# A change to a kernel

A Trainium2 kernel in raw Bass. Each change is traced through the code before it is run; then its result is given, and at the end why.

## The inputs

From the reference program:

~~~python
D_MODEL = 1024
BATCH = 1
SEQ = 1024
DEPTH = 1
DEC_BATCH = 8
DEC_SEQ = 4
PAST_LEN = 4096
PAGE_SIZE = 128
HEAD_DIM = 64
A_HEADS = 4
A_QK = 2 * HEAD_DIM
A_VDIM = 2 * HEAD_DIM
A_WIDTH = A_HEADS * A_VDIM
B_HEADS = 8
B_WIDTH = B_HEADS * HEAD_DIM
MIX_WIDTH = A_WIDTH + B_WIDTH
DILATIONS = ((128, 1), (512, 4), (2048, 16))
B_WINDOW = 2048
COL_SPLITS = (A_HEADS * A_QK, A_HEADS * A_QK, A_WIDTH, B_WIDTH, B_WIDTH, B_WIDTH)
IN_COLS = 2 * A_HEADS * A_QK + A_WIDTH + 3 * B_WIDTH
Q_BLOCK = 128
PEER_HEADS = 8
N_KEYS = 128
N_EXPERTS = N_KEYS * N_KEYS
PEER_TOPK = 16
D_KEY = 128
PEER_BLOCK = 128
RMS_EPS = 1e-6
NEG_INF = -1e30
kernel_name = 'hymba_diffattn_dilated_peer_step'
_drawn_inputs = setup_inputs
def setup_inputs(seed: int = 0) -> dict:
    key = jax.random.key(seed)
    ks = jax.random.split(key, 24)
    f32 = jnp.float32
    n_pages = PAST_LEN // PAGE_SIZE
    n_used = DEC_BATCH * n_pages
    n_phys = n_used + max(1, n_used // 4)
    buf = min(B_WINDOW, PAST_LEN)
    def nrm(k, shape, scale):
        return jax.random.normal(k, shape, f32) * scale
    def gain(k, n):
        return 1.0 + nrm(k, (DEPTH, n), 0.05)
    page_table = jax.random.permutation(ks[4], n_phys)[:n_used].reshape(DEC_BATCH, n_pages).astype(jnp.int32)
    return {
        'x_prompt': nrm(ks[0], (BATCH, SEQ, D_MODEL), 1.0),
        'x_sample': nrm(ks[1], (DEC_BATCH, DEC_SEQ, D_MODEL), 1.0),
        'cache_a_k': nrm(ks[2], (DEPTH, n_phys, PAGE_SIZE, A_HEADS, A_QK), 1.0),
        'cache_a_v': nrm(ks[3], (DEPTH, n_phys, PAGE_SIZE, A_HEADS, A_VDIM), 1.0),
        'page_table': page_table,
        'state_b_k': nrm(ks[5], (DEPTH, DEC_BATCH, buf, B_HEADS, HEAD_DIM), 1.0),
        'state_b_v': nrm(ks[6], (DEPTH, DEC_BATCH, buf, B_HEADS, HEAD_DIM), 1.0),
        'norm1_g': gain(ks[7], D_MODEL),
        'w_in': nrm(ks[8], (DEPTH, D_MODEL, IN_COLS), D_MODEL ** -0.5),
        'qnorm_a': gain(ks[9], HEAD_DIM),
        'knorm_a': gain(ks[10], HEAD_DIM),
        'lambda_q1': nrm(ks[11], (DEPTH, HEAD_DIM), 0.1),
        'lambda_k1': nrm(ks[12], (DEPTH, HEAD_DIM), 0.1),
        'lambda_q2': nrm(ks[13], (DEPTH, HEAD_DIM), 0.1),
        'lambda_k2': nrm(ks[14], (DEPTH, HEAD_DIM), 0.1),
        'subln_g': gain(ks[15], A_VDIM),
        'qnorm_b': gain(ks[16], HEAD_DIM),
        'knorm_b': gain(ks[17], HEAD_DIM),
        'w_out': nrm(ks[18], (DEPTH, MIX_WIDTH, D_MODEL), MIX_WIDTH ** -0.5),
        'norm2_g': gain(ks[19], D_MODEL),
        'peer_wq': nrm(ks[20], (DEPTH, D_MODEL, PEER_HEADS * D_KEY), D_MODEL ** -0.5),
        'peer_subkeys': nrm(ks[21], (DEPTH, PEER_HEADS, 2, N_KEYS, D_KEY // 2), (D_KEY // 2) ** -0.5),
        'peer_u': nrm(ks[22], (DEPTH, N_EXPERTS, D_MODEL), D_MODEL ** -0.5),
        'peer_v': nrm(ks[23], (DEPTH, N_EXPERTS, D_MODEL), 0.25),
    }
def setup_inputs(seed=0):
    import zlib
    import numpy as np
    out = dict(_drawn_inputs(seed))
    spreads = {}
    factors = {'qnorm_b': 4.096}
    for name, (base, spread) in spreads.items():
        noise = np.random.default_rng([zlib.crc32(name.encode()), seed]).standard_normal(out[name].shape)
        drawn = base * np.exp(spread * noise) if base else spread * noise
        out[name] = __import__('jax').numpy.asarray(drawn.astype(out[name].dtype))
    for name, factor in factors.items():
        out[name] = (out[name] * factor).astype(out[name].dtype)
    return out
~~~

## The kernel

This version passes the check below. Parts that the changes do not touch are left out, as marked.

~~~python
from contextlib import ExitStack
import numpy as np
import concourse.bass as bass
from concourse import mybir
F32 = mybir.dt.float32
F32R = mybir.dt.float32r
BF16 = mybir.dt.bfloat16
I32 = mybir.dt.int32
U32 = mybir.dt.uint32
ALU = mybir.AluOpType
ACT = mybir.ActivationFunctionType
AX_X = mybir.AxisListType.X
P = 128
D = 1024
KD = D // P
SEQ = 1024
DB, DQ = 8, 4
NS = DB * DQ
NT = SEQ + NS
TILES = -(-NT // P)
TP = TILES * P
COLS = 3072
SEG = 512
NSEG = COLS // SEG
HD = 64
EPS = 1e-6
NEG = -1e30
# ... lines 28 to 33 stand in the diff
    if not isinstance(value, int) or value > 0:
        eng.wait_ge(sem, value)
def turns(eng, n, body):
    body(0)
    if n > 1:
        with eng.Fori(1, n) as i:
            body(i)
# ... lines 41 to 59 left out
def project(nc, io, sems, ident, bank):
    with ExitStack() as ctx:
        def sb(name, shape, dt=F32):
            return ctx.enter_context(nc.sbuf_tensor(name, shape, dt))
        KH = KD // 2
        w_raw = sb("w_raw", [P, 2, KH, SEG])
        w = [[sb(f"w_{part}{r}", [P, 2, KH, SEG], F32R) for part in ("hi", "lo")] for r in range(2)]
        xn = sb("xn_T", [P, KD, TP])
        x = [[sb(f"x_{part}{r}", [P, KD, P], F32R) for part in ("hi", "lo")] for r in range(3)]
# ... lines 69 to 74 left out
        qkT = [sb(f"qk_T{r}", [P, 4, P]) for r in range(3)]
# ... lines 76 to 87 left out
        x_loaded = [sems(f"x_loaded{r}") for r in range(2)]
# ... lines 89 to 91 left out
        x_hi, x_lo = sems("x_hi_ready"), sems("x_lo_ready")
# ... lines 93 to 99 left out
        QK, K, V = (0, 1, 3, 4), (1, 4), (2, 5)
# ... lines 101 to 113 left out
        def tiles(eng, c, body, between=lambda half: None):
# ... lines 115 to 149 left out
                def store(m, slot):
                    r = ds(tile(m, slot) * P, P)
                    if c in V:
                        sp.wait_ge(h_ready, step(c, m, slot) + 1)
                        sp.dma_start(io["va" if c == 2 else "vb"][r, :], h[slot][:, :]).then_inc(h_stored[slot], 16)
                    else:
                        sp.wait_ge(qkT_ready, nth(c, m, slot) + 1)
                        if c in K:
                            sp.dma_start(io["ka" if c == 1 else "kb"][r, :], hn[slot][:, :]).then_inc(hn_stored[slot], 16)
                        at = 4 * QK.index(c)
                        sp.dma_start(io["qkT"][at:at + 4, :, r].rearrange("b p t -> p b t"), qkT[slot][:, :, :]).then_inc(qkT_stored[slot], 16)
# ... lines 161 to 181 left out
            def products(c, m, slot):
                pe.wait_ge(x_lo, step(c, m, slot) + 1)
                since(pe, h_ready, step(c, m, slot) - 1)
                for k in range(KD):
                    if k % KH == 0:
                        pe.wait_ge(w_lo, 2 * c + k // KH + 1)
                    for a, b in ((0, 0), (0, 1), (1, 0)):
                        ins = nc.tensor.matmul(bank[:, slot, :], x[slot][a][:, k, :], w[c % 2][b][:, k // KH, k % KH, :],
                                               start=(k == 0 and a == b), stop=(k == KD - 1 and a == 1))
                ins.then_inc(made, 1)
# ... lines 192 to 201 left out
                def body(m, slot):
                    products(c, m, slot)
                    t = to_prepare(c, m, slot, 2)
                    if t is not None:
                        transpose_x(t)
                    last = before(c, m, slot)
                    if last and last[0] in QK:
                        transpose_qk(*last)
# ... lines 210 to 260 left out
                def body(m, slot):
                    split_x(c, m, slot)
                    last = before(c, m, slot)
                    if last and last[0] in QK:
                        norm_qk(*last)
                    t = to_prepare(c, m, slot, 1)
                    if t is not None:
                        gain_xT(t)
                    t = to_prepare(c, m, slot, 2)
                    if t is not None:
                        scale_x(t, t % 2)
# ... lines 272 to 326 left out
QT = SEQ // P
NB = 2
def lambda_column(nc, io, sems, out):
    with ExitStack() as ctx:
        def sb(name, shape):
            return ctx.enter_context(nc.sbuf_tensor(name, shape, F32))
        lams = sb("lams", [P, 2, 2, HD])
        prod = sb("lam_prod", [P, 2, HD])
        dots = sb("lam_dots", [P, 2])
# ... lines 336 to 361 left out
def attend_prompt(nc, io, sems, ident, bank, neg_lam, mixer):
    a = mixer == "a"
    with ExitStack() as ctx:
        def sb(name, shape, dt=F32):
            return ctx.enter_context(nc.sbuf_tensor(f"{name}_{mixer}", shape, dt))
        def sem(name):
            return sems(f"{name}_{mixer}")
        MW = 1 if a else 2
# ... lines 370 to 382 left out
        gate = sb("gate", [P, 2 * NB * QT])
        loaded = [sem(f"pr_loaded{u}") for u in range(NB)]
# ... lines 385 to 388 left out
        step = sem("pr_step")
        w_ready = sem("w_ready")
        wT_in_psum = sem("wT_in_psum")
        wT_ready = sem("wT_ready")
# ... lines 393 to 398 stand in the diff
        TURN_GROUPS = NB * MW * sum(GROUPS)
        first_q, first_k = (0, 4) if a else (8, 12)
        v_rows = io["va"] if a else io["vb"]
# ... lines 402 to 405 left out
        def _(sp):
            sp.wait_ge(zeroed, 2 * NB)
            def load(turn, u):
                qt = io["qkT"][ds(turn * NB + (first_q + u), 1), :, 0:SEQ]
                for m in range(2):
                    half = slice(m * HD, (m + 1) * HD)
# ... lines 412 to 418 left out
            def store(turn, n):
                u, i = n // QT, n % QT
                sp.wait_ge(o_ready, turn * TURN_TILES + (n + 1))
                sp.dma_start(io["mix"][i * P:(i + 1) * P, ds(turn * (NB * P) + ((0 if a else SEG) + u * P), P)],
                             o[:, n % 2, :]).then_inc(o_stored[n % 2], 16)
            def turn_of(turn):
                for n in range(TURN_TILES):
                    store(turn, n)
                    if n % QT == QT - 1:
                        load(turn + 1, n // QT)
# ... lines 429 to 436 left out
        def _(pool):
# ... lines 438 to 443 stand in the diff
                u, i = n // QT, n % QT
                for m in range(2):
                    since(pe, s_biased, turn * (2 * TURN_TILES) + max(0, 2 * n + m - 1))
                    for c in range(0, (i + 1) * P, 512):
                        width = min(512, (i + 1) * P - c)
# ... lines 449 to 466 left out
            def weigh_values(turn, n):
                u, i = n // QT, n % QT
                since(pe, o_ready, turn * TURN_TILES + max(0, n - 1))
                width = P // MW
# ... lines 471 to 568 left out
            def turn_of(turn):
                exps(turn, 0)
                for n in range(TURN_TILES):
                    take_weights_T(turn, n)
                    if n + 1 < TURN_TILES:
                        exps(turn, n + 1)
            turns(act, TURNS, turn_of)
PR = P // 4
def attend_sample(nc, io, sems, ident, bank, neg_lam, mixer):
    a = mixer == "a"
    with ExitStack() as ctx:
        def sb(name, shape, dt=F32):
            return ctx.enter_context(nc.sbuf_tensor(f"{name}_s{mixer}", shape, dt))
        def sem(name):
            return sems(f"{name}_s{mixer}")
# ... lines 584 to 590 left out
        width = SEG // heads
# ... lines 592 to 611 left out
        coef = sb("coef", [P, 1])
# ... lines 613 to 615 left out
        gate = sb("gate", [P, C + 1])
# ... lines 617 to 684 left out
            def store(b):
                pool.wait_ge(o_ready, b + 1)
                pool.dma_start(io["mix"][ds(b * DQ + SEQ, DQ), (0 if a else SEG):(SEG if a else D)], o[:, :]).then_inc(o_stored, 16)
# ... lines 688 to 759 left out
            def turn_of(b):
                for c in range(C):
                    scores(b + 1, c)
                    if c == LAG - 1:
                        transpose_exps(b)
                    if c >= LAG:
                        values(b, c - LAG)
                for c in range(C - LAG, C):
                    values(b, c)
                fold(b)
# ... lines 770 to 823 left out
            def turn_of(b):
                scale_output(b)
                blocks(b + 1)
                for c in range(C + 1):
                    bias_scores(b + 1, c)
                take_output(b)
# ... lines 830 to 850 left out
            def turn_of(b):
                take_exps_T(b)
                exps(b + 1)
            turns(act, DB - 1, turn_of)
            take_exps_T(DB - 1)
PH = 8
TOPK = 16
PICKS = PH * TOPK
def mix_and_route(nc, io, sems, ident, bank):
    with ExitStack() as ctx:
        def sb(name, shape, dt=F32):
            return ctx.enter_context(nc.sbuf_tensor(name, shape, dt))
# ... lines 863 to 865 left out
        iota = sb("iota_sb", [P, P])
# ... lines 867 to 879 left out
        hT = sb("h_T", [P, KD, P])
        xr = sb("h_scaled", [P, D])
        x2T = sb("x2_T", [P, KD, P])
# ... lines 883 to 886 left out
        at = sb("best_at", [P, 2 * PH, TOPK], U32)
# ... lines 888 to 898 left out
        picks = sb("picks", [P, 3, PH, TOPK])
        picksT = sb("picks_T", [P, 3, TP])
        gate = sb("gate4", [P, 24])
# ... lines 902 to 905 left out
        x_loaded = sems("x4_loaded")
# ... lines 907 to 935 left out
        picks_ready = sems("picks_ready")
# ... lines 937 to 942 stand in the diff
            sp.dma_start(g2T[:, :], io["g2"]).then_inc(consts_loaded, 16)
            sp.dma_start(subln[:, :], io["subln"]).then_inc(consts_loaded, 16)
            sp.wait_ge(zeroed, 1)
            for c in range(2):
                half = slice(c * HD, (c + 1) * HD)
# ... lines 948 to 953 left out
            def turn_of(t):
                sp.wait_ge(mT_in_psum, t * 2 + 2)
                sp.dma_start(m_rows[:, :], io["mix"][ds(t * P + P, P), :]).then_inc(m_loaded, 16)
                sp.wait_ge(h_ready, t + 1)
                sp.wait_ge(hT_ready, t * 2 + 2)
                sp.wait_ge(x2T_ready, t * 2 + 2)
# ... lines 960 to 965 stand in the diff
            sp.dma_start(io["x2T"][:, :, (TILES - 1) * P:TP].rearrange("k p t -> p k t"), x2T[:, :, :]).then_inc(x2T_stored, 16)
            sp.wait_ge(x2T_stored, 16 * TILES)
            sp.dma_start(io["hT"][:, :, (TILES - 1) * P:TP].rearrange("k p t -> p k t"), hT[:, :, :]).then_inc(hT_stored, 16)
            for n, cols in ((TILES - 1, slice(0, TP - P)), (TILES, slice(TP - P, TP))):
                sp.wait_ge(picksT_ready, n)
# ... lines 971 to 976 stand in the diff
# ... lines 977 to 1033 left out
        def _(act):
# ... lines 1035 to 1042 left out
            def front(t):
                for b in range(2):
                    act.wait_ge(mT_in_psum, t * 2 + b + 1)
                    dst = mT[:, 4 * b:4 * b + 4, :].rearrange("p k t -> p (k t)")
# ... lines 1047 to 1052 left out
                act.wait_ge(hss_ready, t + 1)
# ... lines 1054 to 1059 stand in the diff
                    act.wait_ge(hT_in_psum, t * 2 + b + 1)
                    nc.scalar.copy(hT[:, 4 * b:4 * b + 4, :].rearrange("p k t -> p (k t)"), bank[:, b, :]).then_inc(hT_ready, 1)
# ... lines 1062 to 1090 left out
            def turn_of(t):
                front(t + 1)
                selection(t)
# ... lines 1094 to 1107 left out
        def _(dve):
            S_STEPS = 18
            def norm_mixed(t):
# ... lines 1111 to 1113 left out
                m4 = m_rows[:, 0:SEG].rearrange("p (h e) -> p h e", h=4)
                nc.vector.tensor_tensor(m4, m4, orstd[:, :].unsqueeze(2).broadcast_to([P, 4, P]), ALU.mult).then_inc(m_ready, 1)
            def add_residual(t):
# ... lines 1117 to 1122 stand in the diff
                nc.vector.reciprocal(hrstd[:, :], hstd[:, :]).then_inc(hrstd_ready, 1)
            def top16(n, src, rest, vals, idx, s, t, last_read):
# ... lines 1125 to 1127 left out
                for half in range(2):
                    part = slice(8 * half, 8 * half + 8)
# ... lines 1130 to 1145 left out
            def selection(t, s):
# ... lines 1147 to 1166 left out
                dve.wait_ge(s_step, now())
# ... lines 1168 to 1173 stand in the diff
                        onehot[c][:, :, :, :], side_f[:, c, :, :].unsqueeze(3).broadcast_to([P, PH, TOPK, TOPK]),
                        iota[:, 0:TOPK].unsqueeze(1).unsqueeze(1).broadcast_to([P, PH, TOPK, TOPK]),
                        ALU.is_equal).then_inc(place_equal, 1)
# ... lines 1177 to 1200 left out
            def turn_of(t):
                norm_mixed(t + 1)
                parts = iter((None, add_residual, invert_norm))
                for _ in selection(t, Steps()):
                    part = next(parts, None)
                    if part:
                        part(t + 1)
            turns(dve, TILES - 1, turn_of)
            for _ in selection(TILES - 1, Steps()):
                pass
# ... lines 1211 to 1228 stand in the diff
        gated_ready = sems("gated_ready")
# ... lines 1230 to 1340 stand in the diff
        h_loaded = sems("h5_loaded")
# ... lines 1342 to 1344 left out
        gelu_done = sems("gelu_done")
        weighed = sems("weighed")
        coef_hi, coef_lo = sems("coef_hi_ready"), sems("coef_lo_ready")
# ... lines 1348 to 1354 stand in the diff
            a_part(0, 0)
# ... lines 1356 to 1368 left out
        def _(sp):
            def load_gates(n, i):
                full = io["gates"][:, 0:PIECES * P * HALF].rearrange("p (q i t) -> p q (i t)", q=PIECES, i=P)
                sp.dma_start(g[n][:, 0:PIECES * HALF].rearrange("p (q t) -> p q t", q=PIECES),
                             full[:, :, ds(i * HALF, HALF)]).then_inc(g_loaded[n], 16)
                sp.dma_start(g[n][:, PIECES * HALF:], io["gates"][:, ds(i * REST + PIECES * P * HALF, REST)]).then_inc(g_loaded[n], 16)
            sp.dma_start(u_raw[0][:, :], io["u"][0, :, :]).then_inc(u_loaded[0], 16)
# ... lines 1376 to 1382 stand in the diff
                    if isinstance(s, int) and i == P - 1:
# ... lines 1384 to 1388 left out
            def load_v(s, r):
                if isinstance(s, int) and s == SUPER - 1:
                    return
                for j in range(BLK):
                    sp.wait_ge(v_lo, s * BLK + (j + 1))
                    sp.dma_start(v_raw[j][:, :], io["v"][:, ds(s * BLK + (BLK + j), 1), :].rearrange("p a d -> p (a d)")).then_inc(v_loaded[j], 16)
            pipeline(sp, load, load_v)
# ... lines 1396 to 1417 stand in the diff
                for j in range(BLK):
                    pe.wait_ge(u_hi, s * BLK + (j + 1))
                    pe.wait_ge(u_lo, s * BLK + (j + 1))
                    for c in range(TC):
                        n = j * TC + c
# ... lines 1423 to 1429 stand in the diff
            def outputs(s, r):
                pe.wait_ge(coef_lo, s * BLK + BLK)
                pe.wait_ge(v_lo, s * BLK + BLK)
# ... lines 1433 to 1443 left out
        def _(act):
            def split_u(i, j):
                act.wait_ge(u_loaded[j], 8 * i + (16 - 8 * j))
                since(act, a_in_psum, (i - 1) * TC)
                nc.scalar.copy(u[j][0][:, :], u_raw[j][:, :]).then_inc(u_hi, 1)
            def split_v(s):
                for j in range(BLK):
# ... lines 1451 to 1456 stand in the diff
                for j in range(BLK):
                    i = s * BLK + j
                    if not (isinstance(s, int) and i == P - 1):
                        split_u(i + 1, (j + 1) % BLK)
                    since(act, coef_lo, i - 1)
# ... lines 1462 to 1468 stand in the diff
        @block.vector
        def _(dve):
            def rest(out, raw, hi, ready):
# ... lines 1472 to 1475 left out
            def split_v(s):
                for j in range(BLK):
                    dve.wait_ge(v_hi, s * BLK + (j + 1))
                    rest(v[j][1][:, :], v_raw[j][:, :], v[j][0][:, :], v_lo)
# ... lines 1480 to 1485 stand in the diff
                for j in range(BLK):
# ... lines 1487 to 1513 stand in the diff
def build(nc, io, phases=9):
    with ExitStack() as ctx:
        bank = ctx.enter_context(nc.psum_tensor("banks", [P, 8, 512], F32))
# ... lines 1517 to 1520 left out
            def sems(name):
                own.append(nc.alloc_semaphore(name=name))
                return own[-1]
# ... lines 1524 to 1534 left out
            phase(attend_sample, ident, bank, neg_lam, "b")
# ... lines 1536 to 1542 stand in the diff
def slopes(n):
    return 2.0 ** (-8.0 * np.arange(1, n + 1) / n)
# ... lines 1545 to 1547 left out
def shape_constants():
# ... lines 1549 to 1553 left out
    new = np.arange(DQ)
# ... lines 1555 to 1577 left out
def lay_out(inp):
# ... lines 1579 to 1584 left out
    rows = state_rows()
    tiles_b = len(rows) // P
    kb = a["state_b_k"][0][:, rows].reshape(DB, tiles_b, P, 4, P)
    vb = a["state_b_v"][0][:, rows].reshape(DB, tiles_b, P, SEG)
    m = {
# ... lines 1590 to 1596 left out
        "cache_v": a["cache_a_v"][0].reshape(n_phys, P, SEG),
        "page_table": a["page_table"].reshape(1, -1),
        "win_k": c(kb.transpose(0, 4, 1, 3, 2)).reshape(DB, P, tiles_b * SEG),
# ... lines 1600 to 1613 stand in the diff
    nc = bacc.Bacc("TRN2", target_bir_lowering=False, num_devices=1)
    arrays = lay_out(inputs)
    io = {}
    for name, arr in arrays.items():
        io[name] = nc.dram_tensor(f"in_{name}", arr.shape, mybir.dt.from_np(arr.dtype), kind="ExternalInput").ap()
    for name, shape in OUTS.items():
        io[name] = nc.dram_tensor(f"out_{name}", shape, F32, kind="ExternalOutput").ap()
    for name, shape in SCRATCH.items():
        io[name] = nc.dram_tensor(f"scratch_{name}", shape, F32).ap()
# ... lines 1623 to 1629 stand in the diff
    (kbp, _), (vbp, _) = new("kb", HD), new("vb", HD)
    window = (1, DB, STATE, 8, HD)
    return (y[:SEQ].reshape(1, SEQ, D), y[SEQ:].reshape(DB, DQ, D), kap, vap, kas, vas,
            kbp, vbp, o["win_k_out"].reshape(window), o["win_v_out"].reshape(window))
~~~

## The check

Each version is built for the chip and then run in the instruction-level simulator with its race detector on. The run must end, and the outputs must be finite and agree with the reference within bounds. A version can fail by a data race, a semaphore race, a deadlock, NaN or inf, wrong values, a read of memory that it has not written, or a refusal by the build. The simulator fills memory that was never written with NaN and refuses most reads of bytes that still belong to an earlier tile. The race detector takes semaphore waits and drains, with what follows from them, as order. Queue order serves between TensorE's matmuls and transposes, except in the row-tile case below; on another engine it does not order a compute instruction's write after an earlier compute instruction's read, whatever the distance. It also counts as data races, when nothing orders them, two engines on one PSUM bank and 32-partition quadrant, reads included; two matmuls from different row tiles of one tiling mode into one bank and quadrant; and two Pool instructions in which different Q7 cores both read or both write the same 16 partitions, the cores being counted from each operand's start partition. A wait on an engine's compute instruction covers its earlier compute instructions. Most reads of SBUF or PSUM bytes last written under another tensor's name are refused, padding included.

## Change 1, to the kernel above

~~~diff
--- before.py
+++ after.py
@@ -28,6 +28,9 @@
 PAST, PAGE, STATE = 4096, 128, 2048
 PAGES = PAST // PAGE
 LAM_INIT = 0.8 - 0.6
+GT = 3
+D0 = GT * P
+ND = NT - D0
 DILATIONS = ((128, 1), (512, 4), (2048, 16))
 ds = bass.ds
 def since(eng, sem, value):
@@ -393,6 +396,7 @@
         o_in_psum = sem("o_in_psum")
         o_ready = sem("o_ready")
         o_stored = [sem(f"o_stored{par}") for par in range(2)]
+        window_moved = sem("window_moved")
         TURNS = UNITS // NB
         TURN_TILES = NB * QT
         GROUPS = [-(-(i + 1) // 4) for i in range(QT)]
@@ -438,6 +442,15 @@
             for u in range(NB):
                 for m in range(2):
                     nc.gpsimd.memset(q[u][(1 - m) * HD:(2 - m) * HD, m, :], 0.0).then_inc(zeroed, 1)
+            state, out, new = ("state_k", "win_k_out", "kb") if a else ("state_v", "win_v_out", "vb")
+            move = (STATE - DQ) * SEG
+            src, dst = (io[x].rearrange("b s c -> b (s c)") for x in (state, out))
+            pool.dma_start(dst[:, move:], io[new][SEQ:NT, :].rearrange("(b q) c -> b (q c)", q=DQ)).then_inc(window_moved, 16)
+            for b in range(DB):
+                pool.wait_ge(window_moved, 16 * (b + 1))
+                pool.dma_start(dst[b, 0:move].rearrange("(a c) -> a c", a=64),
+                               src[b, DQ * SEG:].rearrange("(a c) -> a c", a=64)).then_inc(window_moved, 16)
+            pool.wait_ge(window_moved, 16 * (DB + 1))
         @block.tensor
         def _(pe):
             def scores(turn, n):
@@ -937,6 +950,8 @@
         picks_in_psum = sems("picks_in_psum")
         picksT_ready = sems("picksT_ready")
         picksT_stored = sems("picksT_stored")
+        h_rows_stored, xr_rows_stored = sems("h_rows_stored"), sems("xr_rows_stored")
+        picks_rows_stored = sems("picks_rows_stored")
         block = ctx.enter_context(nc.Block())
         @block.sync
         def _(sp):
@@ -960,6 +975,11 @@
                 sp.dma_start(x_rows[:, :], io["x"][ds(t * P + P, P), :]).then_inc(x_loaded, 16)
                 sp.dma_start(io["hT"][:, :, ds(t * P, P)].rearrange("k p t -> p k t"), hT[:, :, :]).then_inc(hT_stored, 16)
                 sp.dma_start(io["x2T"][:, :, ds(t * P, P)].rearrange("k p t -> p k t"), x2T[:, :, :]).then_inc(x2T_stored, 16)
+                sp.dma_start(io["h_rows"][ds(t * P, P), :], h[:, :]).then_inc(h_rows_stored, 16)
+                sp.dma_start(io["xr_rows"][ds(t * P, P), :], xr[:, :]).then_inc(xr_rows_stored, 16)
+                if not (isinstance(t, int) and t == 0):
+                    sp.wait_ge(picks_ready, t)
+                    sp.dma_start(io["picks_rows"][ds(t * P - P, P), :], picks[:, :, :, :].rearrange("p c h s -> p (c h s)")).then_inc(picks_rows_stored, 16)
             turns(sp, TILES - 1, turn_of)
             sp.wait_ge(hT_ready, 2 * TILES)
             sp.wait_ge(x2T_ready, 2 * TILES)
@@ -971,6 +991,9 @@
                 sp.dma_start(io["picksT"][:, :, cols], picksT[:, :, cols]).then_inc(picksT_stored, 16)
             sp.wait_ge(hT_stored, 16 * TILES)
             sp.wait_ge(picksT_stored, 32)
+            sp.wait_ge(h_rows_stored, 16 * (TILES - 1))
+            sp.wait_ge(xr_rows_stored, 16 * (TILES - 1))
+            sp.wait_ge(picks_rows_stored, 16 * (TILES - 2))
         @block.tensor
         def _(pe):
             def front(t):
@@ -1054,6 +1077,7 @@
                 nc.scalar.activation(hstd[:, :], hss[:, :], ACT.Sqrt, bias=eps[:, :], scale=1.0 / D).then_inc(hstd_ready, 1)
                 act.wait_ge(hrstd_ready, t + 1)
                 since(act, x2T_in_psum, t * 2)
+                since(act, xr_rows_stored, t * 16)
                 nc.scalar.activation(xr[:, :], h[:, :], ACT.Copy, scale=hrstd[:, 0:1]).then_inc(xr_ready, 1)
                 since(act, hT_stored, t * 16)
                 for b in range(2):
@@ -1117,6 +1141,7 @@
                 dve.wait_ge(h_in_psum, t + 1)
                 dve.wait_ge(x_loaded, t * 16 + 16)
                 since(dve, hT_in_psum, t * 2)
+                since(dve, h_rows_stored, t * 16)
                 nc.vector.tensor_tensor(h[:, :], bank[:, 2:4, :].rearrange("p b c -> p (b c)"), x_rows[:, :], ALU.add).then_inc(h_ready, 1)
             def invert_norm(t):
                 dve.wait_ge(hstd_ready, t + 1)
@@ -1168,6 +1193,7 @@
                 nc.vector.tensor_copy(side_f[:, :, :, :].rearrange("p c h s -> p (c h s)"),
                                       side[:, :, :, :].rearrange("p c h s -> p (c h s)")).then_inc(s_step, s.up())
                 since(dve, picks_in_psum, t)
+                since(dve, picks_rows_stored, 0 if isinstance(t, int) and t == 0 else 16 * t)
                 dve.wait_ge(s_step, now())
                 for c in range(2):
                     nc.vector.tensor_tensor(
@@ -1211,18 +1237,19 @@
 E_GROUP = 8
 RING = 4
 HALF = P // 2
-PIECES = NT // HALF
-REST = NT % HALF
+PIECES = ND // HALF
+REST = ND % HALF
 def spread_gates(nc, io, sems, bank, x2):
     with ExitStack() as ctx:
         def sb(name, shape, dt=F32):
             return ctx.enter_context(nc.sbuf_tensor(name, shape, dt))
         iota = sb("iota5", [P, P])
-        picksT = sb("picks_T5", [P, 3, TP])
+        picksT = sb("picks_T5", [P, 3, ND])
         row1 = [sb(f"onehot_i1_{r}", [P, E_GROUP, P]) for r in range(RING)]
         row2 = [sb(f"gated_i2_{r}", [P, E_GROUP, P]) for r in range(RING)]
         stage = [sb(f"stage{r}", [P, P * HALF]) for r in range(2)]
-        gate = sb("gate5", [P, P // E_GROUP])
+        x2_raw = sb("x2_raw", [P, ND])
+        gate = sb("gate5", [P, 1])
         picks_loaded = sems("picks_loaded")
         places_ready = sems("places_ready")
         plain_ready = sems("plain_ready")
@@ -1230,111 +1257,109 @@
         rows_used = sems("rows_used")
         staged = sems("staged")
         stored = [sems(f"stage_stored{r}") for r in range(2)]
-        x2_raw = sb("x2_raw", [P, NT])
         x_loaded = sems("x5_loaded")
         x_hi, x_lo = sems("x2_hi_ready"), sems("x2_lo_ready")
+        GROUPS = ND // E_GROUP
         PER_PIECE = HALF // E_GROUP
-        PER_TURN = 2 * PER_PIECE
-        assert PIECES // 2 == KD
+        X_EVERY = GROUPS // KD
+        def split_here(g):
+            return g // X_EVERY if g % X_EVERY == 2 and g // X_EVERY < KD else None
         block = ctx.enter_context(nc.Block())
-        def tiles(eng, body):
-            turns(eng, PIECES // 2, lambda t: body(t, PER_TURN))
-            body(PIECES // 2, REST // E_GROUP)
         @block.sync
         def _(sp):
             sp.dma_start(iota[:, :], io["iota"]).then_inc(picks_loaded, 16)
-            sp.dma_start(picksT[:, :, :], io["picksT"]).then_inc(picks_loaded, 16)
-            sp.dma_start(x2_raw[:, :], io["x2T"][0, :, 0:NT]).then_inc(x_loaded, 16)
-            def load_x(t):
-                sp.wait_ge(x_lo, t + 1)
-                sp.dma_start(x2_raw[:, :], io["x2T"][ds(t + 1, 1), :, 0:NT].rearrange("a p t -> (a p) t")).then_inc(x_loaded, 16)
-            def store(t):
-                for r in range(2):
-                    sp.wait_ge(staged, t * PER_TURN + (r + 1) * PER_PIECE)
-                    sp.dma_start(io["gates"][:, ds(t * (2 * P * HALF) + r * (P * HALF), P * HALF)],
-                                 stage[r][:, :]).then_inc(stored[r], 16)
-            def turn_of(t):
-                load_x(t)
-                store(t)
-            turns(sp, KD - 1, turn_of)
-            store(KD - 1)
-            sp.wait_ge(staged, PIECES * PER_PIECE + REST // E_GROUP)
-            sp.dma_start(io["gates"][:, PIECES * P * HALF:], stage[0][:, 0:P * REST]).then_inc(stored[0], 16)
-            sp.wait_ge(stored[0], 16 * (PIECES // 2 + 1))
-            sp.wait_ge(stored[1], 16 * (PIECES // 2))
+            sp.dma_start(picksT[:, :, :], io["picksT"][:, :, D0:NT]).then_inc(picks_loaded, 16)
+            sp.dma_start(x2_raw[:, :], io["x2T"][0, :, D0:NT]).then_inc(x_loaded, 16)
+            pieces = [(q, HALF) for q in range(PIECES)] + ([(PIECES, REST)] if REST else [])
+            k = 1
+            for q, width in pieces:
+                done = q * PER_PIECE + width // E_GROUP
+                while k < KD and (k - 1) * X_EVERY + 2 < done:
+                    sp.wait_ge(x_lo, k)
+                    sp.dma_start(x2_raw[:, :], io["x2T"][k, :, D0:NT]).then_inc(x_loaded, 16)
+                    k += 1
+                sp.wait_ge(staged, done)
+                sp.dma_start(io["gates"][:, q * P * HALF:q * P * HALF + P * width],
+                             stage[q % 2][:, 0:P * width]).then_inc(stored[q % 2], 16)
+            for r in range(2):
+                sp.wait_ge(stored[r], 16 * len(pieces[r::2]))
         @block.vector
         def _(dve):
             dve.wait_ge(picks_loaded, 32)
-            def one_hots(t, groups):
-                for g in range(groups):
-                    since(dve, rows_used, t * PER_TURN + (g - RING + 1))
-                    toks = ds(t * P + g * E_GROUP, E_GROUP)
-                    nc.vector.memset(gate[:, g:g + 1], 0.0)
-                    if g == 2 and groups == PER_TURN:
-                        dve.wait_ge(x_hi, t + 1)
-                        nc.vector.tensor_tensor(x2[1][:, ds(t, 1), :].rearrange("p a t -> p (a t)"), x2_raw[:, :],
-                                                x2[0][:, ds(t, 1), :].rearrange("p a t -> p (a t)").bitcast(F32),
-                                                ALU.subtract).then_inc(x_lo, 1)
-                    for c, row, ready in ((1, row2, plain_ready), (0, row1, places_ready)):
-                        nc.vector.tensor_tensor(row[g % RING][:, :, :], iota[:, :].unsqueeze(1).broadcast_to([P, E_GROUP, P]),
-                                                picksT[:, c, toks].unsqueeze(2).broadcast_to([P, E_GROUP, P]),
-                                                ALU.is_equal).then_inc(ready, 1)
-            tiles(dve, one_hots)
+            for g in range(GROUPS):
+                since(dve, rows_used, g - RING + 1)
+                toks = slice(g * E_GROUP, (g + 1) * E_GROUP)
+                nc.vector.memset(gate[:, :], 0.0)
+                k = split_here(g)
+                if k is not None:
+                    dve.wait_ge(x_hi, k + 1)
+                    nc.vector.tensor_tensor(x2[1][:, k, :], x2_raw[:, :], x2[0][:, k, :].bitcast(F32),
+                                            ALU.subtract).then_inc(x_lo, 1)
+                for c, row, ready in ((1, row2, plain_ready), (0, row1, places_ready)):
+                    nc.vector.tensor_tensor(row[g % RING][:, :, :], iota[:, :].unsqueeze(1).broadcast_to([P, E_GROUP, P]),
+                                            picksT[:, c, toks].unsqueeze(2).broadcast_to([P, E_GROUP, P]),
+                                            ALU.is_equal).then_inc(ready, 1)
         @block.gpsimd
         def _(pool):
             pool.wait_ge(picks_loaded, 32)
-            def gated(t, groups):
-                for g in range(groups):
-                    pool.wait_ge(plain_ready, t * PER_TURN + (g + 1))
-                    toks = ds(t * P + g * E_GROUP, E_GROUP)
-                    nc.gpsimd.tensor_tensor(row2[g % RING][:, :, :], row2[g % RING][:, :, :],
-                                            picksT[:, 2, toks].unsqueeze(2).broadcast_to([P, E_GROUP, P]),
-                                            ALU.mult).then_inc(gated_ready, 1)
-            tiles(pool, gated)
+            for g in range(GROUPS):
+                pool.wait_ge(plain_ready, g + 1)
+                toks = slice(g * E_GROUP, (g + 1) * E_GROUP)
+                nc.gpsimd.tensor_tensor(row2[g % RING][:, :, :], row2[g % RING][:, :, :],
+                                        picksT[:, 2, toks].unsqueeze(2).broadcast_to([P, E_GROUP, P]),
+                                        ALU.mult).then_inc(gated_ready, 1)
         @block.tensor
         def _(pe):
-            def products(t, groups):
-                for g in range(groups):
-                    pe.wait_ge(places_ready, t * PER_TURN + (g + 1))
-                    pe.wait_ge(gated_ready, t * PER_TURN + (g + 1))
-                    since(pe, staged, t * PER_TURN + max(0, g - 3))
-                    for j in range(E_GROUP):
-                        ins = nc.tensor.matmul(bank[:, 2 * (g % 4) + j // 4, (j % 4) * P:(j % 4 + 1) * P],
-                                               row1[g % RING][:, j, :], row2[g % RING][:, j, :], start=True, stop=True)
-                    ins.then_inc(rows_used, 1)
-            tiles(pe, products)
+            for g in range(GROUPS):
+                pe.wait_ge(places_ready, g + 1)
+                pe.wait_ge(gated_ready, g + 1)
+                since(pe, staged, g - 3)
+                for j in range(E_GROUP):
+                    ins = nc.tensor.matmul(bank[:, 2 * (g % 4) + j // 4, (j % 4) * P:(j % 4 + 1) * P],
+                                           row1[g % RING][:, j, :], row2[g % RING][:, j, :], start=True, stop=True)
+                ins.then_inc(rows_used, 1)
         @block.scalar
         def _(act):
-            def take_products(t, groups):
-                if groups == PER_TURN:
-                    act.wait_ge(x_loaded, t * 16 + 16)
-                    nc.scalar.copy(x2[0][:, ds(t, 1), :].rearrange("p a t -> p (a t)"), x2_raw[:, :]).then_inc(x_hi, 1)
-                width = HALF if groups == PER_TURN else REST
-                for g in range(groups):
-                    r, at = g // PER_PIECE, g % PER_PIECE * E_GROUP
-                    act.wait_ge(rows_used, t * PER_TURN + (g + 1))
-                    if at == 0:
-                        since(act, stored[r], t * 16)
-                    src = bank[:, 2 * (g % 4):2 * (g % 4) + 2, :].rearrange("p b (t i) -> p i (b t)", i=P)
-                    dst = stage[r][:, 0:P * width].rearrange("p (i t) -> p i t", i=P)
-                    nc.scalar.copy(dst[:, :, at:at + E_GROUP], src).then_inc(staged, 1)
-            tiles(act, take_products)
+            for g in range(GROUPS):
+                k = split_here(g)
+                if k is not None:
+                    act.wait_ge(x_loaded, k * 16 + 16)
+                    nc.scalar.copy(x2[0][:, k, :], x2_raw[:, :]).then_inc(x_hi, 1)
+                q, at = g // PER_PIECE, g % PER_PIECE * E_GROUP
+                width = HALF if q < PIECES else REST
+                act.wait_ge(rows_used, g + 1)
+                if at == 0:
+                    since(act, stored[q % 2], 16 * (q // 2))
+                src = bank[:, 2 * (g % 4):2 * (g % 4) + 2, :].rearrange("p b (t i) -> p i (b t)", i=P)
+                dst = stage[q % 2][:, 0:P * width].rearrange("p (i t) -> p i t", i=P)
+                nc.scalar.copy(dst[:, :, at:at + E_GROUP], src).then_inc(staged, 1)
 BLK = 2
 SUPER = P // BLK
-TC = 3
-CH = NT // TC
+TC = 2
+CH = ND // TC
 def run_experts(nc, io, sems, bank, x2):
     with ExitStack() as ctx:
         def sb(name, shape, dt=F32):
             return ctx.enter_context(nc.sbuf_tensor(name, shape, dt))
-        yT = sb("y_T", [P, KD, NT])
+        yT = sb("y_T", [P, KD, ND])
         u_raw = [sb(f"u_raw{j}", [P, KD * P]) for j in range(BLK)]
         u = [[sb(f"u_{part}{j}", [P, KD * P], F32R) for part in ("hi", "lo")] for j in range(BLK)]
         v_raw = [sb(f"v_raw{j}", [P, D]) for j in range(BLK)]
         v = [[sb(f"v_{part}{j}", [P, D], F32R) for part in ("hi", "lo")] for j in range(BLK)]
-        g = [sb(f"gates{j}", [P, NT]) for j in range(BLK)]
-        w = [sb(f"gelu{j}", [P, NT]) for j in range(BLK)]
-        coef = [[[sb(f"coef_{part}{r}{j}", [P, NT], F32R) for part in ("hi", "lo")] for j in range(BLK)] for r in range(2)]
+        g = [sb(f"gates{j}", [P, ND]) for j in range(BLK)]
+        w = [sb(f"gelu{j}", [P, ND]) for j in range(BLK)]
+        coef = [[[sb(f"coef_{part}{r}{j}", [P, ND], F32R) for part in ("hi", "lo")] for j in range(BLK)] for r in range(2)]
+        PK = P // SUPER
+        UNITS_S = PK * GT
+        picks = sb("picks_tok", [P, GT, 3, P])
+        expert = sb("expert_tok", [P, GT, P], U32)
+        x_tok = sb("x_tok", [P, GT, D])
+        y_tok = sb("y_tok", [P, GT, D])
+        u_tok = [sb(f"u_tok{r}", [P, D]) for r in range(GT)]
+        v_tok = [sb(f"v_tok{r}", [P, D]) for r in range(GT)]
+        dots = [sb(f"dots{r}", [P, PK, GT]) for r in range(2)]
+        share = sb("share", [P, PK, GT])
+        gate = sb("gate6", [P, 1])
         u_loaded = [sems(f"u_loaded{j}") for j in range(BLK)]
         g_loaded = [sems(f"g_loaded{j}") for j in range(BLK)]
         v_loaded = [sems(f"v_loaded{j}") for j in range(BLK)]
@@ -1348,7 +1373,15 @@
         y_in_psum = sems("y_in_psum")
         y_added = sems("y_added")
         y_stored = sems("y_stored")
-        window_moved = sems("window_moved")
+        tok_loaded = sems("tok_loaded")
+        tok_step = sems("tok_step")
+        experts_ready = sems("experts_ready")
+        u_tok_loaded = [sems(f"u_tok_loaded{r}") for r in range(GT)]
+        v_tok_loaded = [sems(f"v_tok_loaded{r}") for r in range(GT)]
+        dotted = sems("dotted")
+        dots_gelu = sems("dots_gelu")
+        share_ready = sems("share_ready")
+        v_tok_added = sems("v_tok_added")
         AN, YN = BLK * TC, KD * TC
         block = ctx.enter_context(nc.Block())
         def pipeline(eng, a_part, y_part):
@@ -1376,7 +1409,7 @@
             sp.dma_start(v_raw[0][:, :], io["v"][:, 0, :]).then_inc(v_loaded[0], 16)
             sp.dma_start(v_raw[1][:, :], io["v"][:, 1, :]).then_inc(v_loaded[1], 16)
             load_gates(0, 0)
-            sp.dma_start(yT[:, :, :], io["hT"][:, :, 0:NT].rearrange("k p t -> p k t")).then_inc(h_loaded, 16)
+            sp.dma_start(yT[:, :, :], io["hT"][:, :, D0:NT].rearrange("k p t -> p k t")).then_inc(h_loaded, 16)
             def load(s, r):
                 for j in range(BLK):
                     i, n = s * BLK + j, (j + 1) % BLK
@@ -1396,22 +1429,32 @@
             for k in range(KD):
                 sp.wait_ge(y_added, SUPER * YN - (KD - 1 - k) * TC)
                 sp.dma_start(io["yT"][k, :, :], yT[:, k, :]).then_inc(y_stored, 16)
-            sp.wait_ge(y_stored, 16 * KD)
+            sp.wait_ge(v_tok_added, SUPER * UNITS_S)
+            sp.dma_start(io["y_rows"].rearrange("(n p) d -> p n d", p=P), y_tok[:, :, :]).then_inc(y_stored, 16)
+            sp.wait_ge(y_stored, 16 * (KD + 1))
         @block.gpsimd
         def _(pool):
-            move = (STATE - DQ) * SEG
-            pool.wait_ge(h_loaded, 16)
-            n = 0
-            for state, out, new in (("state_k", "win_k_out", "kb"), ("state_v", "win_v_out", "vb")):
-                src, dst = (io[x].rearrange("b s c -> b (s c)") for x in (state, out))
-                pool.dma_start(dst[:, move:], io[new][SEQ:NT, :].rearrange("(b q) c -> b (q c)", q=DQ)).then_inc(window_moved, 16)
-                for b in range(DB):
-                    n += 1
-                    pool.wait_ge(window_moved, 16 * n)
-                    pool.dma_start(dst[b, 0:move].rearrange("(a c) -> a c", a=64),
-                                   src[b, DQ * SEG:].rearrange("(a c) -> a c", a=64)).then_inc(window_moved, 16)
-                n += 1
-                pool.wait_ge(window_moved, 16 * n)
+            rows = slice(0, D0)
+            pool.dma_start(picks[:, :, :, :].rearrange("p n c k -> p n (c k)"),
+                           io["picks_rows"][rows, :].rearrange("(n p) c -> p n c", p=P)).then_inc(tok_loaded, 16)
+            pool.dma_start(u_tok[0][:, :], io["g2_row"].partition_broadcast(P).rearrange("p a d -> p (a d)")).then_inc(tok_loaded, 16)
+            pool.dma_start(x_tok[:, :, :], io["xr_rows"][rows, :].rearrange("(n p) d -> p n d", p=P)).then_inc(tok_loaded, 16)
+            pool.dma_start(y_tok[:, :, :], io["h_rows"][rows, :].rearrange("(n p) d -> p n d", p=P)).then_inc(tok_loaded, 16)
+            def fetch(table, buf, n, loaded):
+                k, tile = n // GT, n % GT
+                pool.indirect_dma_start(
+                    out=buf[tile][:, :], out_offset=None, in_=io[table],
+                    in_offset=bass.IndirectOffsetOnAxis(ap=expert[:, tile, k:k + 1], axis=0)).then_inc(loaded[tile], 16)
+            pool.wait_ge(experts_ready, 1)
+            for n in range(P * GT):
+                since(pool, dotted, n - GT + 1)
+                fetch("u_rows", u_tok, n, u_tok_loaded)
+                if n >= UNITS_S:
+                    since(pool, v_tok_added, n - UNITS_S - GT + 1)
+                    fetch("v_rows", v_tok, n - UNITS_S, v_tok_loaded)
+            for n in range(P * GT - UNITS_S, P * GT):
+                since(pool, v_tok_added, n - GT + 1)
+                fetch("v_rows", v_tok, n, v_tok_loaded)
         @block.tensor
         def _(pe):
             def activations(s, r):
@@ -1423,7 +1466,7 @@
                         since(pe, gelu_done, s * AN + (n - 3))
                         for k in range(KD):
                             for a, b in ((0, 0), (0, 1), (1, 0)):
-                                ins = nc.tensor.matmul(bank[:, (AN * r + n) % 4, 0:CH], u[j][a][:, k * P:(k + 1) * P],
+                                ins = nc.tensor.matmul(bank[:, n % 4, 0:CH], u[j][a][:, k * P:(k + 1) * P],
                                                        x2[b][:, k, c * CH:(c + 1) * CH], start=(k == 0 and a == b),
                                                        stop=(k == KD - 1 and a == 1))
                         ins.then_inc(a_in_psum, 1)
@@ -1451,6 +1494,9 @@
                     act.wait_ge(v_loaded[j], s * 16 + 16)
                     since(act, y_in_psum, s * YN)
                     nc.scalar.copy(v[j][0][:, :], v_raw[j][:, :]).then_inc(v_hi, 1)
+            def gelu_dots(s, r):
+                act.wait_ge(dotted, s * UNITS_S + UNITS_S)
+                nc.scalar.activation(dots[r][:, :, :], dots[r][:, :, :], ACT.Gelu).then_inc(dots_gelu, 1)
             def gelus(s, r):
                 if not (isinstance(s, int) and s == 0):
                     split_v(s - 1)
@@ -1462,7 +1508,11 @@
                     for c in range(TC):
                         n = j * TC + c
                         act.wait_ge(a_in_psum, s * AN + (n + 1))
-                        nc.scalar.activation(w[j][:, c * CH:(c + 1) * CH], bank[:, (AN * r + n) % 4, 0:CH], ACT.Gelu).then_inc(gelu_done, 1)
+                        nc.scalar.activation(w[j][:, c * CH:(c + 1) * CH], bank[:, n % 4, 0:CH], ACT.Gelu).then_inc(gelu_done, 1)
+                    act.wait_ge(weighed, i + 1)
+                    since(act, y_in_psum, s * YN - YN)
+                    nc.scalar.copy(coef[r][j][0][:, :], w[j][:, :]).then_inc(coef_hi, 1)
+                gelu_dots(s, r)
             split_u(0, 0)
             pipeline(act, gelus, lambda s, r: None)
             split_v(SUPER - 1)
@@ -1480,6 +1530,26 @@
             def coef_rest(i, r, j):
                 dve.wait_ge(coef_hi, i + 1)
                 rest(coef[r][j][1][:, :], w[j][:, :], coef[r][j][0][:, :], coef_lo)
+            def dot(s, r, n):
+                k, tile = n // GT, n % GT
+                dve.wait_ge(u_tok_loaded[tile], s * (16 * PK) + 16 * (k + 1))
+                since(dve, dots_gelu, s - 1)
+                nc.vector.memset(gate[:, :], 0.0)
+                nc.vector.tensor_tensor_reduce(u_tok[tile][:, :], u_tok[tile][:, :], x_tok[:, tile, :], 1.0, 0.0, ALU.mult, ALU.add,
+                                               dots[r][:, k, tile:tile + 1]).then_inc(dotted, 1)
+            def shares(s, r):
+                dve.wait_ge(dots_gelu, s + 1)
+                since(dve, v_tok_added, s * UNITS_S)
+                nc.vector.tensor_tensor(share[:, :, :], dots[r][:, :, :],
+                                        picks[:, :, 2, ds(s * PK, PK)].rearrange("p n k -> p k n"), ALU.mult).then_inc(share_ready, 1)
+                dve.wait_ge(share_ready, s + 1)
+            def add_tok(s, n):
+                k, tile = n // GT, n % GT
+                dve.wait_ge(v_tok_loaded[tile], s * (16 * PK) + 16 * (k + 1))
+                since(dve, v_tok_added, s * UNITS_S + (n - GT + 1))
+                out = y_tok[:, tile, :]
+                nc.vector.scalar_tensor_tensor(out, v_tok[tile][:, :], share[:, k, tile:tile + 1], out,
+                                               ALU.mult, ALU.add).then_inc(v_tok_added, 1)
             def weigh(s, r):
                 if not (isinstance(s, int) and s == 0):
                     split_v(s - 1)
@@ -1487,27 +1557,41 @@
                     i = s * BLK + j
                     if not (isinstance(s, int) and i == P - 1):
                         split_u(i + 1, (j + 1) % BLK)
+                    for n in range(j * UNITS_S // BLK, (j + 1) * UNITS_S // BLK):
+                        dot(s, r, n)
                     dve.wait_ge(gelu_done, s * AN + (j + 1) * TC)
                     dve.wait_ge(g_loaded[j], s * 32 + 32)
                     nc.vector.tensor_tensor(w[j][:, :], w[j][:, :], g[j][:, :], ALU.mult).then_inc(weighed, 1)
-                    dve.wait_ge(weighed, i + 1)
-                    since(dve, y_in_psum, s * YN - YN)
-                    nc.vector.tensor_copy(coef[r][j][0][:, :], w[j][:, :]).then_inc(coef_hi, 1)
-                    if j < BLK - 1 or (isinstance(s, int) and s == 0):
-                        coef_rest(i, r, j)
+                    if j:
+                        coef_rest(i - 1, r, j - 1)
+                if isinstance(s, int) and s == 0:
+                    coef_rest(BLK - 1, r, BLK - 1)
             def add(s, r):
+                last = isinstance(s, int) and s == SUPER - 1
                 since(dve, y_added, s * YN)
+                shares(s, r)
+                done = 0
                 for n in range(YN):
                     k, c = n // TC, n % TC
                     dve.wait_ge(y_in_psum, s * YN + (n + 1))
                     out = yT[:, k, c * CH:(c + 1) * CH]
                     nc.vector.tensor_tensor(out, out, bank[:, 4 + n % 4, 0:CH], ALU.add).then_inc(y_added, 1)
-                    if n == 2 and not (isinstance(s, int) and s == SUPER - 1):
+                    if n == 2 and not last:
                         coef_rest(s * BLK + (2 * BLK - 1), 1 - r, BLK - 1)
+                    while done < UNITS_S * (n + 1) // YN:
+                        add_tok(s, done)
+                        done += 1
             def add_last(s, r):
                 if isinstance(s, int) and s == SUPER - 1:
                     split_v(s)
                 add(s, r)
+            dve.wait_ge(tok_loaded, 64)
+            nc.vector.scalar_tensor_tensor(expert[:, :, :], picks[:, :, 0, :], float(P), picks[:, :, 1, :],
+                                           ALU.mult, ALU.add).then_inc(tok_step, 1)
+            for tile in range(GT):
+                nc.vector.tensor_tensor(x_tok[:, tile, :], x_tok[:, tile, :], u_tok[0][:, :], ALU.mult).then_inc(tok_step, 1)
+            dve.wait_ge(tok_step, 1 + GT)
+            nc.vector.memset(gate[:, :], 0.0).then_inc(experts_ready, 1)
             split_u(0, 0)
             dve.wait_ge(h_loaded, 16)
             pipeline(dve, weigh, add_last)
@@ -1536,7 +1620,7 @@
         if phases >= 4:
             phase(mix_and_route, ident, bank)
             with ExitStack() as later:
-                x2 = [later.enter_context(nc.sbuf_tensor(f"x2_{part}", [P, KD, NT], F32R)) for part in ("hi", "lo")]
+                x2 = [later.enter_context(nc.sbuf_tensor(f"x2_{part}", [P, KD, ND], F32R)) for part in ("hi", "lo")]
                 phase(spread_gates, bank, x2)
                 if phases >= 5:
                     phase(run_experts, bank, x2)
@@ -1600,14 +1684,15 @@
         "win_v": c(vb.transpose(0, 2, 1, 3)).reshape(DB, P, tiles_b * SEG),
         "state_k": a["state_b_k"].reshape(DB, STATE, SEG), "state_v": a["state_b_v"].reshape(DB, STATE, SEG),
         "sub_keys": c(a["peer_subkeys"][0].transpose(1, 3, 0, 2)).reshape(P, 8, P),
+        "u_rows": a["peer_u"][0], "v_rows": a["peer_v"][0], "g2_row": a["norm2_g"],
         "u": c(a["peer_u"][0].reshape(P, P, KD, P).transpose(1, 3, 2, 0)).reshape(P, P, KD * P),
         "v": a["peer_v"][0].reshape(P, P, D),
     }
     m.update(shape_constants())
     return m
 OUTS = {"ka": (TP, SEG), "va": (TP, SEG), "kb": (TP, SEG), "vb": (TP, SEG),
-        "win_k_out": (DB, STATE, SEG), "win_v_out": (DB, STATE, SEG), "yT": (KD, P, NT)}
-SCRATCH = {"qkT": (16, P, TP), "mix": (TP, D), "picksT": (P, 3, TP), "gates": (P, P * NT), "hT": (KD, P, TP), "x2T": (KD, P, TP)}
+        "win_k_out": (DB, STATE, SEG), "win_v_out": (DB, STATE, SEG), "yT": (KD, P, ND), "y_rows": (D0, D)}
+SCRATCH = {"qkT": (16, P, TP), "mix": (TP, D), "picksT": (P, 3, TP), "gates": (P, P * ND), "h_rows": (TP, D), "xr_rows": (TP, D), "picks_rows": (TP, 3 * P), "hT": (KD, P, TP), "x2T": (KD, P, TP)}
 def kernel(**inputs):
     import concourse.bacc as bacc
     from concourse.bass_utils import run_bass_kernel_spmd as run
@@ -1623,7 +1708,7 @@
     build(nc, io)
     got = run(nc, [{f"in_{k}": v for k, v in arrays.items()}], core_ids=[0]).results[0]
     o = {name: np.asarray(got[f"out_{name}"]) for name in OUTS}
-    y = o["yT"].reshape(D, NT).T
+    y = np.concatenate([o["y_rows"], o["yT"].reshape(D, ND).T])
     new = lambda name, width: (o[name][:SEQ].reshape(1, 1, SEQ, -1, width),
                                o[name][SEQ:NT].reshape(1, DB, DQ, -1, width))
     (kap, kas), (vap, vas) = new("ka", P), new("va", P)
~~~

### Trace

1. Hunks in order.
- Constants `GT = 3`, `D0 = 384`, `ND = 1056 - 384 = 672`.
- `attend_prompt`: semaphore `window_moved`; the window copies run on the Pool queue, K under mixer a and V under mixer b.
- `mix_and_route`: semaphores `h_rows_stored`, `xr_rows_stored`, `picks_rows_stored`; three new stores in SP `turn_of`; three final waits; one new wait each before writes of `xr` (ACT), `h` and `picks` (DVE).
- `spread_gates`: token range shrunk to `ND`, loops unrolled, `x2_raw` split on a new schedule, stages indexed `q % 2`.
- `run_experts`: `TC = 2`, token-side buffers, indirect fetches on Pool, dots, shares and adds on DVE, the `coef_hi` copy moved to ACT.
- `build`, `lay_out`, `OUTS`, `SCRATCH`, `kernel`: shapes and new tables.

2. Window move. Mixer a: one tail store, then eight copies, copy b waiting for `16 * (b + 1)`; the last wait is 16 * 9 = 144, and 1 + 8 DMAs give 144. `move = 2044 * 512`, divisible by 64. The tail `dst[:, move:]` and the heads `0:move` are disjoint. The tail's sources are `kb` and `vb` rows 1024 to 1055, written in the projection phase, before these phases. Mixer b uses separate outputs. The counts balance.

3. `h_rows` and `xr_rows`. TILES = ceil(1056/128) = 9. `turns(sp, TILES - 1, turn_of)` runs t = 0, then 1..7: eight stores each, 128 in total. The final waits ask 16 * 8 = 128. `add_residual(t)` waits `h_rows_stored >= 16 t`: t = 1 needs tile 0's store, issued in SP turn 0; t = 8 needs 128, issued by turn 7. DVE reaches `add_residual(8)` as a part of turn 7, while SP turn 7 waits, before its `h_rows` store, only for `mT_in_psum >= 16`, `h_ready >= 8` (tile 7), `hT_ready >= 16` and `x2T_ready >= 16`. No circle. `front(8)` on ACT likewise needs `xr_rows_stored >= 128`, which is reached.

4. Are the data stored by then complete? The SP turn waits `h_ready, t + 1` and `x2T_ready, t * 2 + 2` before the new lines; x2T of tile t derives from `xr` of tile t, so `xr` is written. That closes the reads.

5. `picks_rows`. SP: `if not (isinstance(t, int) and t == 0)`, wait `picks_ready >= t`, store to rows `t * P - P`.
- t = 0: none.
- t = 1: tile 0, count 16.
- t = 4: tile 3, count 64.
- t = 7: tile 6, count 112.
Seven stores. The end of the SP program agrees: `sp.wait_ge(picks_rows_stored, 16 * (TILES - 2))` = 112.

6. Which value does DVE ask for? `since(dve, picks_rows_stored, 0 if isinstance(t, int) and t == 0 else 16 * t)`, placed in `selection(t, s)`.
- selection(0): 0, no wait.
- selection(1): 16, from SP turn 1, which needs `picks_ready >= 1` (selection 0 finished) and tile-1 values prepared in turn 0. Satisfied.
- selection(4): 64, tile 3 stored in SP turn 4. Satisfied.
- selection(7): 112, tile 6 stored in SP turn 7. Satisfied.
- selection(8): called after the loop by `for _ in selection(TILES - 1, Steps())`, t = 8, asks 128.

7. Does anything supply the eighth store, tile 7? The SP tail after `turns` is printed whole: `hT_ready` and `x2T_ready` waits, the x2T store with `x2T_stored`, the hT store with `hT_stored`, the two `picksT` stores, the final waits. None increments `picks_rows_stored`. The semaphore is a new name, so unchanged left-out lines cannot increment it, and the diff's only `then_inc(picks_rows_stored, 16)` is inside `turn_of`. The maximum is 112, and 112 < 128.

8. Could the helper drop the wait? `since` skips only integer values not above 0: `if not isinstance(value, int) or value > 0: eng.wait_ge(sem, value)`. With 128 the wait is emitted. Could the loop run one more turn? `Fori(1, n)` with n = 8 must end at 7: turn t loads `x` rows `ds(t * P + P, P)` from a nine-tile array, so t = 7 already takes tile 8. DVE therefore stops before the one-hots of tile 8. `picks` of tile 8 is never made, so neither is its `picksT`, and SP stays at `sp.wait_ge(picksT_ready, 9)`.

9. Is there a build refusal first? `run_experts` per partition: x2 43008, yT 21504, u_raw and u 24576, v_raw and v 24576, g and w 10752, coef 21504, picks 4608, expert 1536, x_tok and y_tok 24576, u_tok and v_tok 24576, dots, share and gate 76. Total 201292 bytes against about 212992, with 11700 left for the shared constants. `spread_gates`: 43008 + 512 + 8064 + 32768 + 32768 + 65536 + 2688 + 4 = 185348 bytes. Both have room. The indirect fetches are issued on gpsimd, the engine the Trainium skill's DMA page gives for indirect DMAs.

10. `spread_gates`: PIECES = 10, REST = 32, GROUPS = 84, X_EVERY = 10, splits at g = 2, 12, .., 72 for k = 0..7. SP loads k = 1 before `staged >= 8`, after `x_lo >= 1` from g = 2; k = 7 loads at q = 7 (62 < 64) and is used at g = 72. Eleven pieces; stage 0 takes six stores, stage 1 five, matching `len(pieces[r::2])`.

11. `run_experts`: AN = 4, YN = 16, UNITS_S = 6. Sixty-four steps give 384 units, equal to `P * GT`. The `coef_hi` copy waits `weighed >= i + 1`; `coef_rest` waits `coef_hi`; the write of w[j] waits `coef_lo >= i - 1`, covering block i - 2. `shares` ends with a wait on its own `share_ready`, ordering its reads of `dots` before later writes. No fault found here, and this phase lies after the hang anyway.

12. Weighing. The earlier phase's change balances, and no printed line gives an ordering fault before the last selection. The count fault in step 6 depends on no schedule: DVE asks 128 of a semaphore that can reach only 112. The forecast is a hang in `mix_and_route` at the last tile.

Verdict before the run: it deadlocks (chance of passing: 3 in 100).

### Result

The version deadlocked.

~~~text
DeadlockException: Deadlock detected!
simulate(): machine quiescent with 15 timeline(s) still parked — deadlock:
  The program has branches, so an instruction said to be still to come may never run.
  Core 0: DVE is stuck at I-12240 (EventSemaphore, just before kernel.py:1199): picks_rows_stored (Sem141) is 112 and must be >= 128. Everything found on this core that adds to it has run; SP I-10957 (DMACopy, kernel.py:982) is the last in program order.
  Core 0: SP is stuck at I-10968 (DMACopy, kernel.py:991): picksT_ready (Sem137) is 8 and must be >= 9. ACT I-11651 (TensorCopy, kernel.py:1110) would add 1, but comes 2 instructions after I-11649, where ACT is stuc
~~~

## Trying a fix

Steps 6 and 7: DVE's 128 is `selection(8)`, SP's line is its consequence; the message is cut in ACT's part. Tile 7 is never stored, so cap at 112. Likewise, Pool's `v_rows` fetch 3 needs `add_tok` 0, behind dot 10, whose `u_rows` fetch queues after it: lag 9.

~~~diff
--- before.py
+++ after.py
@@ -1194,5 +1194,5 @@
                                       side[:, :, :, :].rearrange("p c h s -> p (c h s)")).then_inc(s_step, s.up())
                 since(dve, picks_in_psum, t)
-                since(dve, picks_rows_stored, 0 if isinstance(t, int) and t == 0 else 16 * t)
+                since(dve, picks_rows_stored, 16 * min(t, TILES - 2) if isinstance(t, int) else 16 * t)
                 dve.wait_ge(s_step, now())
                 for c in range(2):
@@ -1450,8 +1450,8 @@
                 since(pool, dotted, n - GT + 1)
                 fetch("u_rows", u_tok, n, u_tok_loaded)
-                if n >= UNITS_S:
-                    since(pool, v_tok_added, n - UNITS_S - GT + 1)
-                    fetch("v_rows", v_tok, n - UNITS_S, v_tok_loaded)
-            for n in range(P * GT - UNITS_S, P * GT):
+                if n >= UNITS_S + GT:
+                    since(pool, v_tok_added, n - UNITS_S - 2 * GT + 1)
+                    fetch("v_rows", v_tok, n - UNITS_S - GT, v_tok_loaded)
+            for n in range(P * GT - UNITS_S - GT, P * GT):
                 since(pool, v_tok_added, n - GT + 1)
                 fetch("v_rows", v_tok, n, v_tok_loaded)
~~~

Tiles 0 to 6 supply 112, and only tiles 0 to 2 are read back. With lag 9, `u_rows` fetch 6s+11 follows `v_rows` fetch 6s+1, which needs 6s-1 adds of the 6s done; fetch 6s+5 needs 6s+12 dots, all made by `weigh(s+1)`. The risk is in phases not yet run: the single-column `gate` is rewritten by successive memsets, which may count as a race. Passing is somewhat likelier than not. Chance of passing: 62 in 100.

The patched version failed with a data race.

~~~text
RaceCondition: Single-core race (core 0)
WRITE(gate5) without proper synchronization with prior op WRITE(gate5) which is DVE instruction #2679, but this WRITE is only synchronized with DVE instructions through #2678.
Prior Instruction I-12331 : DVE Memset wait:S[picks_loaded]>=32 out=[dt.float32@gate5_set:[[1, 128], [1, 1]]] mode=Const constant=0 
Current Instruction I-12334 : DVE Memset out=[dt.float32@gate5_set:[[1, 128], [1, 1]]] mode=Const constant=0 
~~~

### A second try, on top of the first

The first fault is gone: the run now reaches `spread_gates`, where another one that it hid shows. The lag in `run_experts` is still untested. The message names two memsets of `gate5`, I-12331 and I-12334, three instructions apart. Change 1 cut `gate` from a column per group to `[P, 1]`, so groups 0 and 1 write the same bytes, while `since(dve, rows_used, g - RING + 1)` emits no wait before g = 4; even afterwards, it does not cover group g - 1. Distinct columns restore what was there: `ND // E_GROUP` is 84, one per group, and cost no wait. The same slip stands in `dot` with `gate6`. There, fetch N waits for N - 2 `dotted`, so memset N - 3 is covered and `GT` columns, indexed by `tile`, suffice; `experts_ready` covers the first three.

~~~diff
--- before.py
+++ after.py
@@ -1250,5 +1250,5 @@
         stage = [sb(f"stage{r}", [P, P * HALF]) for r in range(2)]
         x2_raw = sb("x2_raw", [P, ND])
-        gate = sb("gate5", [P, 1])
+        gate = sb("gate5", [P, ND // E_GROUP])
         picks_loaded = sems("picks_loaded")
         places_ready = sems("places_ready")
@@ -1290,5 +1290,5 @@
                 since(dve, rows_used, g - RING + 1)
                 toks = slice(g * E_GROUP, (g + 1) * E_GROUP)
-                nc.vector.memset(gate[:, :], 0.0)
+                nc.vector.memset(gate[:, g:g + 1], 0.0)
                 k = split_here(g)
                 if k is not None:
@@ -1360,5 +1360,5 @@
         dots = [sb(f"dots{r}", [P, PK, GT]) for r in range(2)]
         share = sb("share", [P, PK, GT])
-        gate = sb("gate6", [P, 1])
+        gate = sb("gate6", [P, GT])
         u_loaded = [sems(f"u_loaded{j}") for j in range(BLK)]
         g_loaded = [sems(f"g_loaded{j}") for j in range(BLK)]
@@ -1535,5 +1535,5 @@
                 dve.wait_ge(u_tok_loaded[tile], s * (16 * PK) + 16 * (k + 1))
                 since(dve, dots_gelu, s - 1)
-                nc.vector.memset(gate[:, :], 0.0)
+                nc.vector.memset(gate[:, tile:tile + 1], 0.0)
                 nc.vector.tensor_tensor_reduce(u_tok[tile][:, :], u_tok[tile][:, :], x_tok[:, tile, :], 1.0, 0.0, ALU.mult, ALU.add,
                                                dots[r][:, k, tile:tile + 1]).then_inc(dotted, 1)
~~~

Each `gate5` column is written once, and a `gate6` column is rewritten only after the load that followed its previous dot. The columns add 332 and 8 bytes per partition, within the room counted in step 9. What remains is `run_experts`, not yet reached: its waits on `w`, `coef`, `dots` and `share` balance on recount, and the fetch lag closes its circle, but a fault in left-out lines could still show. Passing is the likelier outcome. Chance of passing: 72 in 100.

The patched version passed the check.

The run confirms the whole patched version, though it was not run on a chip. The cap cures the hang. The columns only quiet the check: every memset of `gate5` and `gate6` writes 0.0, and no printed line reads either tile, so one column would hold the same values. No run tested the fetch lag or `gate6` alone. The lag breaks its circle, which the second try calls closing it, and it rests on an order of `weigh` and `add` inferred with `pipeline` left out. Neither change 1 nor the patch stores tile 7's row block in `picks_rows`, which nothing reads. The patch lets `v_rows` fetches trail by 9 units instead of 6.

## Why change 1 failed

A wait above the sum of all increments never passes, and a wait before a reuse need cover only the earlier reads and writes that really happen. Before the change no printed DMA read `picks`, and `since(dve, picks_in_psum, t)` guarded its rewrite. A chip would hang too, since the Trainium skill's page on debugging hangs lists unsatisfiable semaphore waits as a cause.

The second fault falls under another rule: the race detector wants a semaphore path or a drain even between two writes of one Vector queue to the same bytes. Before the change the 16 columns of `gate` gave each group of a turn its own bytes. A column came back only a turn later, after `since(dve, rows_used, t * PER_TURN + (g - RING + 1))` had covered its earlier memset.

The trace in hindsight. The forecast was right. Steps 5 to 7 decided it; the result confirms them, and step 8's SP stall.

Step 9 is false in "185348 bytes": `row1` and `row2` take 32768 together, not each, so the total is 152580; the room remains.

Step 10 passed over the one-column `gate5`, which the second run refused.

Step 11's "No fault found here" missed the same slip in `gate6` and a circle of waits, neither of them shown by a run. Pool would hold back the `u_rows` fetch 10 until an add that comes after dot 10. The order is inferable: `coef_rest(s * BLK + (2 * BLK - 1), 1 - r, BLK - 1)` inside `add` waits for a `coef_hi` that depends on the next `weigh`.

To carry over. Compare the largest value that a wait asks, in peeled calls too, with the sum of all increments of its semaphore; a store loop that skips a trip gives fewer. When one queue interleaves two fetch streams, check that a wait for one stream does not hold back fetches which its consumer needs first. When a scratch tile shrinks so that successive writes share bytes, check that a semaphore wait or a drain orders them.
